# A change to a kernel

A Trainium2 kernel in Tile for eight cores. Each change is traced through the code before it is run; then its result is given, and at the end why.

## The inputs

From the reference program:

~~~python
D_MODEL = 1024
BATCH = 1
SEQ = 256
DEPTH = 2
A_HEADS = 8
A_HEAD_DIM = 64
A_ROT_DIM = A_HEAD_DIM // 4
A_WIDTH = A_HEADS * A_HEAD_DIM
MOBA_BLOCK = 256
MOBA_TOPK = 3
MOBA_Q_CHUNK = 16
B_HEADS = 8
B_NOPE_DIM = 64
B_ROPE_DIM = 32
B_QK_DIM = B_NOPE_DIM + B_ROPE_DIM
B_V_DIM = 64
B_WIDTH = B_HEADS * B_V_DIM
B_Q_RANK = 384
B_KV_RANK = 256
ATTN_Q_BLOCK = 128
ROPE_THETA = 500000.0
N_BRANCH = 2
EPS = 1e-6
NEG = -1e30
D_FF = 2816
N_EXPERTS = 8
EXPERT_TOPK = 2
N_DENSE = (DEPTH + 1) // 2
N_MOE = DEPTH // 2
IN_SPLITS = (A_WIDTH, A_WIDTH, A_WIDTH, B_Q_RANK, B_KV_RANK, B_ROPE_DIM, N_BRANCH * D_MODEL)
IN_WIDTH = sum(IN_SPLITS)
SPLIT_IDX = tuple(int(v) for v in np.cumsum(IN_SPLITS)[:-1])
kernel_name = "hybrid_moba_mla_gated_moe_block"
_drawn_inputs = setup_float32
def setup_float32(seed: int = 0) -> dict:
    key = jax.random.key(0)
    ks = jax.random.split(key, 24)
    f32 = jnp.float32
    def w(k, shape, fan_in):
        return jax.random.normal(k, shape, f32) * (fan_in ** -0.5)
    def g(k, shape):
        return 1.0 + 0.1 * jax.random.normal(k, shape, f32)
    return {
        "x": jax.random.normal(ks[0], (BATCH, SEQ, D_MODEL), f32),
        "attn_norm": g(ks[1], (DEPTH, D_MODEL)),
        "w_in": w(ks[2], (DEPTH, D_MODEL, IN_WIDTH), D_MODEL),
        "moba_q_norm": g(ks[3], (DEPTH, A_HEAD_DIM)),
        "moba_k_norm": g(ks[4], (DEPTH, A_HEAD_DIM)),
        "mla_cq_norm": g(ks[5], (DEPTH, B_Q_RANK)),
        "w_uq": w(ks[6], (DEPTH, B_Q_RANK, B_HEADS * B_QK_DIM), B_Q_RANK),
        "mla_ckv_norm": g(ks[7], (DEPTH, B_KV_RANK)),
        "w_ukv": w(ks[8], (DEPTH, B_KV_RANK, B_HEADS * (B_NOPE_DIM + B_V_DIM)), B_KV_RANK),
        "mla_q_norm": g(ks[9], (DEPTH, B_QK_DIM)),
        "mla_k_norm": g(ks[10], (DEPTH, B_QK_DIM)),
        "w_branch_a": w(ks[11], (DEPTH, A_WIDTH, D_MODEL), A_WIDTH),
        "w_branch_b": w(ks[12], (DEPTH, B_WIDTH, D_MODEL), B_WIDTH),
        "w_out": w(ks[13], (DEPTH, D_MODEL, D_MODEL), D_MODEL),
        "ffn_norm": g(ks[14], (DEPTH, D_MODEL)),
        "dense_w_gate_up": w(ks[15], (N_DENSE, D_MODEL, 2 * D_FF), D_MODEL),
        "dense_w_down": w(ks[16], (N_DENSE, D_FF, D_MODEL), D_FF),
        "router_w": w(ks[17], (N_MOE, D_MODEL, N_EXPERTS), D_MODEL),
        "expert_w_gate_up": w(ks[18], (N_MOE, N_EXPERTS, D_MODEL, 2 * D_FF), D_MODEL),
        "expert_w_down": w(ks[19], (N_MOE, N_EXPERTS, D_FF, D_MODEL), D_FF),
    }
def setup_float32(seed=0):
    import zlib
    import numpy as np
    out = dict(_drawn_inputs(seed))
    spreads = {}
    factors = {}
    for name, (base, spread) in spreads.items():
        noise = np.random.default_rng([zlib.crc32(name.encode()), seed]).standard_normal(out[name].shape)
        drawn = base * np.exp(spread * noise) if base else spread * noise
        out[name] = __import__('jax').numpy.asarray(drawn.astype(out[name].dtype))
    for name, factor in factors.items():
        out[name] = (out[name] * factor).astype(out[name].dtype)
    return out
def setup_inputs():
    return {k: jnp.asarray(v).astype(jnp.bfloat16) for k, v in setup_float32(0).items()}
~~~

## The kernel

This version passes the check below. Parts that the changes do not touch are left out, as marked.

~~~python
# ... lines 1 to 3 stand in the diff
from concourse.masks import make_identity
BF = mybir.dt.bfloat16
F32 = mybir.dt.float32
AF = mybir.ActivationFunctionType
ALU = mybir.AluOpType
AX = mybir.AxisListType
GROUPS = [list(range(8))]
EPS = 1e-6
NEG = -1e30
THETA = 500000.0
FA = (8, 8, 6)
ROWS = "R (b a) f -> S (R b) a f"
W8 = ("core_a", "core_b", "hbm")
def input_shard_spec():
    return {
        "w_uq": (None, None, W8),
        "w_ukv": (None, None, W8),
        "w_branch_a": (None, None, W8),
        "w_branch_b": (None, None, W8),
        "w_out": (None, None, W8),
        "dense_w_down": (None, None, W8),
        "expert_w_gate_up": (None, W8, None, None),
        "expert_w_down": (None, W8, None, None),
    }
def rope_consts(dim, rot, start):
    half = rot // 2
    inv = THETA ** (-np.arange(0, rot, 2, dtype=np.float32) / np.float32(rot))
    ang = np.arange(256, dtype=np.float32)[:, None] * inv[None, :].astype(np.float32)
    c, s = np.cos(ang), np.sin(ang)
    ct = np.ones((256, dim), np.float32)
    ct[:, start:start + half] = c
    ct[:, start + half:start + rot] = c
    st = np.concatenate([-s, s], axis=1).astype(np.float32)
    pack = lambda t: np.ascontiguousarray(t.reshape(2, 128, -1).transpose(1, 0, 2))
    return pack(ct), pack(st)
def kernel(tc, ins, outs):
    nc = tc.nc
    out = outs[0]
    with (
# ... lines 43 to 49 stand in the diff
    def __init__(self, tc, nc, ins, out, wp, ap, tp, pp):
        self.tc, self.nc, self.ins, self.out = tc, nc, ins, out
        self.wp, self.ap, self.tp, self.pp = wp, ap, tp, pp
        self.pid = nc.sync.partition_id()
    def ps(self, shape, dtype=F32):
        return self.pp.tile(shape, dtype, name="ps", tag="ps")
    def load_consts(self):
        nc, wp = self.nc, self.wp
        self.ident = wp.tile([128, 128], BF, name="ident")
        make_identity(nc, self.ident[:])
        self.identf = wp.tile([128, 128], F32, name="identf")
        nc.vector.tensor_copy(out=self.identf[:], in_=self.ident[:])
        self.onesf = wp.tile([128, 128], F32, name="onesf")
        nc.gpsimd.memset(self.onesf[:], 1.0)
        self.onesb = wp.tile([128, 128], BF, name="onesb")
        nc.gpsimd.memset(self.onesb[:], 1.0)
        self.mean1 = wp.tile([128, 1], BF, name="mean1")
# ... lines 67 to 72 stand in the diff
            nc.gpsimd.affine_select(
                out=self.mask[:, j, :], in_=self.mask[:, j, :], compare_op=ALU.is_ge,
                fill=NEG, base=j * 128, pattern=[[-1, 256]], channel_multiplier=1,
            )
        self.tri = wp.tile([128, 128], BF, name="tri")
        nc.gpsimd.memset(self.tri[:], 1.0)
        nc.gpsimd.affine_select(
            out=self.tri[:], in_=self.tri[:], compare_op=ALU.is_gt,
            fill=0.0, base=0, pattern=[[1, 128]], channel_multiplier=-1,
        )
        self.iota = wp.tile([128, 128], BF, name="iota")
        nc.gpsimd.iota(self.iota[:], pattern=[[1, 128]], base=0, channel_multiplier=0,
                       allow_small_or_imprecise_dtypes=True)
        parts, o = [], 0
        self.rope = {}
        for nm, dim, rot, start in (("a", 64, 16, 0), ("b", 96, 32, 64)):
            for nm2, arr in zip("cs", rope_consts(dim, rot, start)):
                n = arr.shape[1] * arr.shape[2]
                parts.append(arr.reshape(128, n))
# ... lines 92 to 98 stand in the diff
        self.rope = {k: t[:, a:a + n].rearrange("p (j d) -> p j d", j=2) for k, (a, n) in self.rope.items()}
        self.rope_load = lambda: nc.scalar.dma_start(out=t[:], in_=d[:, :])
    def dma(self, out, in_):
        i = self.nc.sync.dma_start(out=out, in_=in_)
        if self.after is not None:
            self.tc.add_manual_dep(i.ins, self.after.ins.name, mybir.DependencyInfo(mybir.DependencyClass.Sync, mybir.DependencyReason.DATA), reason="load order")
        return i
    def hook(self, name, inst):
        self.after = inst
        for f in self.plan.get(name, ()):
            f()
        self.after = None
    def load_x(self):
        nc, ap, x = self.nc, self.ap, self.ins["x"]
        self.x0 = ap.tile([128, 2, 1024], BF, name="x0", tag="x0")
        for j in range(2):
            nc.sync.dma_start(out=self.x0[:, j], in_=x[0, j * 128:(j + 1) * 128, :])
    def load_x0s(self):
        self.x0s = self.tp.tile([128, 2, 128], BF, name="x0s", tag="xtb")
        self.dma(self.x0s[:], self.ins["x"][0, :, bass.ds(self.pid * 128, 128)].rearrange("(j p) d -> p j d", p=128))
    def carve(self, l):
        t = self.wp.tile([128, 8192], BF, name=f"mix{l}", tag=f"mix{l}")
        o = 0
        d = {}
        for n, sz in (("zr", 640), ("qkv", 1792), ("g", 2048), ("uq", 288), ("ukv", 256), ("bra", 512), ("brb", 512), ("out", 1024)):
# ... lines 124 to 128 left out
        d["uq"] = d["uq"].rearrange("p (a c) -> p a c", a=3)
        d["ukv"] = d["ukv"].rearrange("p (a c) -> p a c", a=2)
# ... lines 131 to 135 left out
    def load_small(self, l, d, eng):
        nc, wp, ins = self.nc, self.wp, self.ins
        if l == 0:
            d["gnb"] = wp.tile([128, 8], BF, name="gn0")
            eng.dma_start(out=d["gnb"][:], in_=ins["attn_norm"][0].rearrange("(k p) -> p k", p=128))
        for key, n, src in (("guq", 3, "mla_cq_norm"), ("gukv", 2, "mla_ckv_norm")):
            d[key] = wp.tile([128, n], BF, name=f"{key}{l}")
            eng.dma_start(out=d[key][:], in_=ins[src][l].rearrange("(p a) -> p a", a=n))
        for nm, dim, qn, kn in (("a", 64, "moba_q_norm", "moba_k_norm"), ("b", 96, "mla_q_norm", "mla_k_norm")):
            g = d["qkn" + nm] = wp.tile([128, 2, dim], BF, name=f"g{nm}{l}")
            for i, n in enumerate((qn, kn)):
                eng.dma_start(out=g[:, i], in_=ins[n][l].partition_broadcast(128))
# ... lines 148 to 151 left out
    def load_u(self, l, d):
        self.dma(d["uq"], self.ins["w_uq"][l].rearrange("(p a) c -> p a c", a=3))
        self.dma(d["ukv"], self.ins["w_ukv"][l].rearrange("(p a) c -> p a c", a=2))
    def load_qkv(self, l, d):
        for i in range(3):
            self.win(l, d["qkv"][:, :, i * 64:(i + 1) * 64], bass.ds(self.pid * 64 + i * 512, 64), 64)
        self.win(l, d["qkv"][:, :, 192:224], slice(2176, 2208), 32)
# ... lines 159 to 165 left out
    def fold_u(self, d):
        for key, n, c in (("uq", 3, 96), ("ukv", 2, 128)):
            self.nc.gpsimd.tensor_tensor(out=d[key], in0=d[key], in1=d["g" + key][:].unsqueeze(2).to_broadcast([128, n, c]), op=ALU.mult)
    def permute_z(self, l, d):
        z = d["z"] = self.wp.tile([128, 8, 80], BF, name=f"wz{l}", tag="wz")
        z5 = z[:].rearrange("p k (b a) -> p k b a", a=5)
        for a in range(5):
            src = d["zr"][:, :, a:48:3] if a < 3 else d["zr"][:, :, 45 + a:80:2]
            self.nc.vector.tensor_copy(out=z5[:, :, :, a], in_=src)
    def tables(self, l, d):
        nc, wp = self.nc, self.wp
        for nm, dim, rot, start in (("a", 64, 16, 0), ("b", 96, 32, 64)):
            half = rot // 2
            g = d["qkn" + nm]
            C = wp.tile([128, 2, 2, dim], F32, name=f"C{nm}{l}", tag=f"C{nm}")
            S = wp.tile([128, 2, 2, rot], F32, name=f"S{nm}{l}", tag=f"S{nm}")
            for j in range(2):
                nc.gpsimd.tensor_tensor(out=C[:, j], in0=g[:], in1=self.rope[nm + "c"][:, j].unsqueeze(1).to_broadcast([128, 2, dim]), op=ALU.mult)
                for h in range(2):
                    o = start + (1 - h) * half
                    nc.gpsimd.tensor_tensor(out=S[:, j, :, h * half:(h + 1) * half], in0=g[:, :, o:o + half],
                                            in1=self.rope[nm + "s"][:, j, h * half:(h + 1) * half].unsqueeze(1).to_broadcast([128, 2, half]), op=ALU.mult)
            d["C" + nm], d["S" + nm] = C, S
    def load_wgu(self, d):
        d["gu"] = self.wp.tile([128, 8, 2, 352], BF, name="wgu", tag="wgu")
# ... lines 191 to 193 left out
    def load_wdn(self, d):
        d["dn"] = self.wp.tile([128, 22, 128], BF, name="wdn", tag="wdn")
# ... lines 196 to 200 left out
    def load_ffn_small(self, moe):
        nc, wp, ins = self.nc, self.wp, self.ins
        og = wp.tile([128, 4], BF, name="ogb")
        for i, v in enumerate((ins["ffn_norm"][0], ins["attn_norm"][1], ins["ffn_norm"][1])):
            nc.sync.dma_start(out=og[:, i:i + 1], in_=v[bass.ds(self.pid * 128, 128)].rearrange("(p c) -> p c", c=1))
        self.og = wp.tile([128, 3], F32, name="og")
        nc.vector.tensor_copy(out=self.og[:], in_=og[:, 0:3])
        rw = moe["rw"] = wp.tile([128, 8, 10], BF, name="rw")
        nc.sync.dma_start(out=rw[:, :, 0:8], in_=ins["router_w"][0].rearrange("(k p) e -> p k e", p=128))
        nc.sync.dma_start(out=rw[:, :, 8:9], in_=ins["router_w"][0, :, bass.ds(self.pid, 1)].rearrange("(k p) e -> p k e", p=128))
    def scale_res(self, i):
        self.xresg = self.tp.tile([128, 256], F32, name="xrg")
        self.nc.vector.tensor_scalar(out=self.xresg[:], in0=self.xres[:], scalar1=self.og[:, i:i + 1], scalar2=None, op0=ALU.mult)
    def load_gu(self, d, t0, n, tag=None):
        w = self.wp.tile([128, n, 8, 2, 256], BF, name=f"egu{t0}", tag=tag or f"egu{t0}")
        src = self.ins["expert_w_gate_up"][0, 0].rearrange("(k p) (i c) -> p k i c", p=128, i=2)
        for m in range(n):
            for i in range(2):
                self.dma(w[:, m, :, i], src[:, :, i, (t0 + m) * 256:(t0 + m + 1) * 256])
# ... lines 220 to 226 left out
    def bcast(self, dst, src, pattern):
        i = self.nsem
        self.nsem += 1
        inc = self.cc.remote_dma_broadcast_einops(dst, src, remote_sem=self.cc.sems[i], **pattern)
        self.cc.wait_inc(self.cc.sems[i], inc, acquire=[dst])
    def gather(self, name, src, pattern="R p f -> S p R f"):
        self.bcast(self.ag[name], src, dict(repeat=pattern, **({"sizes": {"b": 16}} if pattern == ROWS else {})))
# ... lines 234 to 239 left out
        self.tc.add_manual_dep(inst.ins, after.ins.name, mybir.DependencyInfo(mybir.DependencyClass.NoSync, mybir.DependencyReason.DATA), reason="order")
    def act(self, *a, **kw):
        i = self.nc.scalar.activation(*a, **kw)
        self.order(i, self.loaded)
        self.acts.append(i)
        return i
    def rsqrt(self, out, in_, scale=1.0, bias=0.0):
        self.act(out, in_, AF.Ln, scale=scale, bias=bias)
        self.act(out, out, AF.Exp, scale=-0.5)
    def token_stats(self, src):
        nc = self.nc
        ms = self.tp.tile([128, 2], F32, name="ms")
        nc.vector.tensor_reduce(out=ms[:], in_=src.rearrange("p r j -> p j r"), axis=AX.X, op=ALU.add)
        return self.finish_stats(ms)
    def finish_stats(self, ms):
        nc = self.nc
        mse = self.tp.tile([128, 2], F32, name="mse", bufs=2)
        nc.vector.tensor_scalar(out=mse[:], in0=ms[:], scalar1=EPS, scalar2=None, op0=ALU.add)
        r = self.tp.tile([128, 2], F32, name="r", bufs=2)
        self.rsqrt(r[:], mse[:])
        return mse, r
    def rbc(self, r):
        nc = self.nc
        ps = self.ps([128, 256])
        for j in range(2):
            dg = self.tp.tile([128, 128], F32, name="dg")
            nc.vector.tensor_scalar(out=dg[:], in0=self.identf[:], scalar1=r[:, j:j + 1], scalar2=None, op0=ALU.mult)
            nc.tensor.matmul(ps[:, j * 128:(j + 1) * 128], self.onesf[:], dg[:], start=True, stop=True)
# ... lines 268 to 304 stand in the diff
        nc.scalar.copy(out=PT[:, 2], in_=p1[:])
        p0 = self.ps([128, 2, 128])
# ... lines 307 to 317 stand in the diff
        for k in range(8):
            nc.tensor.matmul(pz[:], mix["z"][:, k], xT[:, k], start=(k == 0), stop=(k == 7))
        z = tp.tile([80, 256], BF, name="z")
        nc.vector.tensor_copy(out=z[:], in_=pz[:])
        self.gather(f"z{l}", z[:], ROWS)
        zq = tp.tile([80, 256], BF, name="zsq")
        nc.scalar.activation(zq[:], pz[:], AF.Square)
        pst = self.ps([128, 2, 2])
        for j in range(2):
            nc.tensor.matmul(pst[:, j], zq[:, j * 128:(j + 1) * 128], self.selc[:], start=True, stop=True)
        st = tp.tile([128, 4], F32, name="zst")
        ev = nc.vector.tensor_copy(out=st[:], in_=pst[:].rearrange("p a b -> p (a b)"))
        self.gather(f"s{l}", st[:])
        self.hook(f"s{l}", ev)
        mse, r = get_stats()
        e1 = tp.tile([128, 2], F32, name="e1")
        nc.vector.tensor_scalar(out=e1[:], in0=mse[:], scalar1=EPS, scalar2=None, op0=ALU.mult)
        pq = self.ps([128, 2, 256])
# ... lines 336 to 432 stand in the diff
            for a in range(4):
                nc.tensor.matmul(pb[:], mix["br" + n][:, a], self.ag[f"y{n}{l}"][:, a], start=(a == 0), stop=(a == 3))
            t = tp.tile([128, 256], F32, name="m" + n)
            nc.vector.tensor_tensor(out=t[:], in0=gt[:, i], in1=pb[:], op=ALU.mult)
            m.append(t)
        mg = tp.tile([128, 256], BF, name="mg")
# ... lines 439 to 444 stand in the diff
            nc.tensor.matmul(px[:], mix["out"][:, R], ma[:, R], start=(R == 0), stop=(R == 7))
        return self.residual(f"x{l}", px, 2 * l)
    def residual(self, name, px, gi):
        nc, tp = self.nc, self.tp
# ... lines 449 to 454 stand in the diff
        sq = tp.tile([128, 256], BF, name="xsq")
        nc.scalar.activation(sq[:], xr[:], AF.Square)
        if gi == 2:
            pr = self.ps([128, 2, 128], BF)
            for j in range(2):
                nc.tensor.transpose(pr[:, j], xb[:, j * 128:(j + 1) * 128], self.ident[:])
            xtb = tp.tile([128, 2, 128], BF, name="xtb")
            nc.vector.tensor_copy(out=xtb[:], in_=pr[:])
            self.gather("xtok", xtb[:], "R p j d -> S p j R d")
        ps = self.ps([128, 2])
        for j in range(2):
            nc.tensor.matmul(ps[:, j:j + 1], sq[:, j * 128:(j + 1) * 128], self.mean1[:], start=True, stop=True)
        st = tp.tile([128, 2], F32, name="xst")
        ev = nc.vector.tensor_copy(out=st[:], in_=ps[:])
        self.gather("t" + name, st[:])
        self.hook(name, ev)
        if gi < 2:
            self.scale_res(gi + 1)
        else:
            pr = self.ps([128, 2, 128])
# ... lines 475 to 477 left out
            nc.scalar.copy(out=self.xrt[:], in_=pr[:])
        return self.ag[name], lambda: self.token_stats(self.ag["t" + name])
    def ffn(self, xT, get_stats, w):
        nc, tp = self.nc, self.tp
        mse, r = get_stats()
        rb = None
        self.table("silu")
        o = 0
        for t, na in enumerate(FA):
            n = 16 * na
            pgu = self.ps([128, 2, 256])
            for i in range(2):
                for k in range(8):
                    lw = w["gu"][:, k, i, o * 16:(o + na) * 16]
                    nc.tensor.matmul(pgu[0:n, i], lw, xT[:, k], start=(k == 0), stop=(k == 7))
            if rb is None:
                rb = self.rbc(r)
            o += na
            g = tp.tile([128, 256], F32, name="fg", tag="m" + "aba"[t])
            nc.vector.tensor_tensor(out=g[0:n], in0=pgu[0:n, 0], in1=rb[0:n], op=ALU.mult)
            th = tp.tile([128, 256], BF, name="th", tag="P" + "aba"[t])
            self.act(th[0:n], g[0:n], AF.Silu)
            u = tp.tile([128, 256], BF, name="fu", tag="PT" + "aba"[t])
            nc.vector.tensor_tensor(out=u[0:n], in0=pgu[0:n, 1], in1=rb[0:n], op=ALU.mult)
            ac = tp.tile([128, 256], BF, name="ac", tag=("Ta", "Tb", "mg")[t])
# ... lines 503 to 508 stand in the diff
        for t, na in enumerate(FA):
            for a in range(na):
                nc.tensor.matmul(px[:], w["dn"][:, o], self.ag[f"f{t}"][:, a], start=(o == 0), stop=(o == 21))
                o += 1
        return self.residual("xf", px, 1)
    def moe(self, xT, get_stats, w):
        nc, tp = self.nc, self.tp
        xtok = self.ag["xtok"]
        pl = self.ps([128, 2, 9])
        for j in range(2):
            for k in range(8):
                nc.tensor.matmul(pl[:, j], xT[:, k, j * 128:(j + 1) * 128], w["rw"][:, k, 0:9], start=(k == 0), stop=(k == 7))
        mse, r = get_stats()
        top = tp.tile([128, 2, 8], F32, name="top")
        for j in range(2):
            nc.vector.max(out=top[:, j], in_=pl[:, j, 0:8])
        selb = tp.tile([128, 2], BF, name="selb")
        nc.vector.tensor_tensor(out=selb[:], in0=pl[:, :, 8], in1=top[:, :, 1], op=ALU.is_ge)
        ex = tp.tile([128, 2, 2], F32, name="ex")
        nc.vector.tensor_tensor(out=ex[:, :, 0], in0=pl[:, :, 8], in1=top[:, :, 0], op=ALU.subtract)
        nc.vector.tensor_tensor(out=ex[:, :, 1], in0=top[:, :, 1], in1=top[:, :, 0], op=ALU.subtract)
        for j in range(2):
            self.act(ex[:, j], ex[:, j], AF.Exp, scale=r[:, j:j + 1])
        den = tp.tile([128, 2], F32, name="den")
        nc.vector.tensor_scalar(out=den[:], in0=ex[:, :, 1], scalar1=1.0, scalar2=None, op0=ALU.add)
        nc.vector.reciprocal(out=den[:], in_=den[:])
        gate = tp.tile([128, 2], F32, name="gate")
        nc.vector.tensor_tensor(out=gate[:], in0=ex[:, :, 0], in1=den[:], op=ALU.mult)
        pos = self.ps([128, 2])
# ... lines 538 to 541 left out
        nc.vector.tensor_scalar(out=slot[:], in0=selb[:], scalar1=-1024.0, scalar2=1024.0, op0=ALU.mult, op1=ALU.add)
        nc.vector.tensor_tensor(out=slot[:], in0=slot[:], in1=pos[:], op=ALU.add)
        part = self.base["m"][:].rearrange("p (j d) -> p j d", j=2)
        self.expert(w, xtok, slot, r, gate, part)
        a2a = self.ag["a2a"]
        self.bcast(a2a, part.rearrange("p j (s d) -> p j s d", s=8), dict(rearrange="R p j S d -> S p R j d"))
        pf = self.ps([128, 256])
        for R in range(8):
            nc.tensor.matmul(pf[:], self.ident[:], a2a[:, R].rearrange("p j d -> p (j d)"), start=(R == 0), stop=(R == 7))
        fin = tp.tile([128, 2, 128], BF, name="fin")
        nc.vector.tensor_tensor(out=fin[:], in0=pf[:].rearrange("p (j d) -> p j d", j=2), in1=self.xrt[:], op=ALU.add)
        fa = self.ag["fin"]
        self.bcast(fa, fin[:], dict(repeat="R p j d -> S p j R d"))
        nc.sync.dma_start(out=self.out[0].rearrange("(j p) d -> p j d", p=128), in_=fa.rearrange("p j r d -> p j (r d)"))
    def expert(self, w, xtok, slot, r, gate, part):
        nc, tp = self.nc, self.tp
        C = 128
        selr = tp.tile([128, 2, C], BF, name="selr")
        selg = tp.tile([128, 2, C], BF, name="selg")
        for j in range(2):
            nc.vector.tensor_scalar(out=selr[:, j], in0=self.iota[:], scalar1=slot[:, j:j + 1], scalar2=r[:, j:j + 1], op0=ALU.is_equal, op1=ALU.mult)
            nc.vector.tensor_scalar(out=selg[:, j], in0=self.iota[:], scalar1=slot[:, j:j + 1], scalar2=gate[:, j:j + 1], op0=ALU.is_equal, op1=ALU.mult)
        h = tp.tile([128, 8, C], BF, name="hsel", tag="gt")
        for g in range(2):
            ph = self.ps([128, 4, C])
# ... lines 567 to 570 left out
            (nc.vector.tensor_copy if g else nc.scalar.copy)(out=h[:, g * 4:g * 4 + 4], in_=ph[:])
        pT = self.ps([C, 2, 128], BF)
        for j in range(2):
            nc.tensor.transpose(pT[:, j], selg[:, j], self.ident[:])
        sgT = tp.tile([C, 2, 128], BF, name="sgT")
        nc.scalar.copy(out=sgT[:], in_=pT[:])
        self.table("silu")
        act = self.wp.tile([128, 22, C], BF, name="eact", tag="wdn")
        for t in range(22):
            pgu = self.ps([128, 2, C])
# ... lines 581 to 583 left out
            th = tp.tile([128, C], F32, name="eth", bufs=3)
            self.act(th[:], pgu[:, 0], AF.Silu)
            nc.vector.tensor_tensor(out=act[:, t], in0=th[:], in1=pgu[:, 1], op=ALU.mult)
        py = [self.ps([C, 512]) for _ in range(2)]
        for t in range(22):
            for i in range(2):
                nc.tensor.matmul(py[i][:], act[:, t], w["dn"][t // 2][:, t % 2, i * 512:(i + 1) * 512], start=(t == 0), stop=(t == 21))
        y = tp.tile([C, 1024], BF, name="ey", tag="sq")
        nc.vector.tensor_copy(out=y[:, 0:512], in_=py[0][:])
        nc.scalar.copy(out=y[:, 512:1024], in_=py[1][:])
        for i in range(2):
            for j in range(2):
                po = self.ps([128, 512])
                nc.tensor.matmul(po[:], sgT[:, j], y[:, i * 512:(i + 1) * 512], start=True, stop=True)
                (nc.vector.tensor_copy if j else nc.scalar.copy)(out=part[:, j, i * 512:(i + 1) * 512], in_=po[:])
    def run(self):
        nc, tc, ap = self.nc, self.tc, self.ap
        self.load_consts()
        self.base = base = {n: ap.tile([128, 2048], BF, name="ag_" + n) for n in ("z", "ya", "yb", "m", "x")}
        st = ap.tile([128, 8, 4], F32, name="ag_s")
        tx = {n: ap.tile([128, 8, 2], F32, name="ag_t" + n) for n in ("x0", "xf", "x1")}
        self.ag = {"t" + n: t[:] for n, t in tx.items()}
        g3 = lambda n, rows=128: base[n][:].rearrange("p (r f) -> p r f", r=8)[0:rows]
        for l in "01":
            self.ag["z" + l] = g3("z")[:, 0:5]
            self.ag["s" + l] = st[:]
            self.ag["ya" + l] = g3("ya")[:, 0:4]
            self.ag["yb" + l] = g3("yb")[:, 0:4]
            self.ag["m" + l] = g3("m")
            self.ag["x" + l] = g3("x")
        for t, n in enumerate(("z", "ya", "yb")):
            self.ag[f"f{t}"] = g3(n)[:, 0:FA[t]]
        self.ag["xf"] = g3("x")
        self.ag["xtok"] = base["yb"][:].rearrange("p (j r d) -> p j r d", r=8, j=2)
# ... lines 618 to 625 stand in the diff
            dense, moe = {}, {"gu": [None] * 11, "dn": [None] * 11}
            gu = lambda t0, n=1, tag=None: lambda: self.load_gu(moe, t0, n, tag)
            dn = lambda pool, lo, n, tag=None: lambda: self.load_dn(moe, pool, lo, n, tag)
            self.plan = {
                "s0": [lambda: self.load_g(0, m0), lambda: self.load_bo(0, m0), lambda: self.load_ffn_small(moe), lambda: self.scale_res(0),
                       lambda: self.load_wgu(dense), lambda: self.load_small(1, m1, nc.sync)],
                "y0": [lambda: self.load_wdn(dense), lambda: self.load_z(1, m1)],
                "m0": [lambda: self.load_u(1, m1), lambda: self.load_qkv(1, m1)],
                "x0": [lambda: self.load_g(1, m1), lambda: self.load_bo(1, m1)],
                "f2": [gu(0)],
                "xf": [gu(1)],
                "s1": [gu(2, 2, "mix0"), gu(4)],
                "y1": [gu(5)],
                "m1": [gu(6)],
                "x1": [gu(7, 1, "wgu"), gu(8), gu(9), gu(10)] + [dn(self.wp, i, 1) for i in range(5)]
                      + [dn(ap, 5, 1, "xT0"), dn(ap, 6, 1, "x0"), dn(self.wp, 7, 4, "mix1")],
            }
            self.table("ln")
            self.load_x()
# ... lines 645 to 647 left out
            self.selc = self.wp.tile([80, 2], BF, name="selc")
            nc.vector.tensor_copy(out=self.selc[:], in_=self.selt[0:80])
# ... lines 650 to 655 left out
            xT = ap.tile([128, 8, 256], BF, name="xT0", tag="xT0")
            for j in range(2):
                pt = self.ps([128, 8, 128], BF)
                for k in range(8):
                    nc.tensor.transpose(pt[:, k], self.x0[:, j, k * 128:(k + 1) * 128], self.ident[:])
                v = xT[:, :, j * 128:(j + 1) * 128]
                n = 4 if j else 8
                nc.vector.tensor_tensor(out=v[:, 8 - n:], in0=pt[:, 8 - n:], in1=m0["gnb"][:, 8 - n:].unsqueeze(2).to_broadcast([128, n, 128]), op=ALU.mult)
                for k in range(8 - n):
                    nc.scalar.activation(v[:, k], pt[:, k], AF.Copy, scale=gnf[:, k:k + 1])
            self.fold_u(m0)
            pr = self.ps([128, 2, 128], BF)
            for j in range(2):
                nc.tensor.transpose(pr[:, j], self.x0s[:, j], self.ident[:])
# ... lines 670 to 672 left out
            x0q = self.tp.tile([128, 1024], BF, name="x0q", tag="gt")
            for j in range(2):
                nc.scalar.activation(x0q[:], self.x0[:, j], AF.Square, scale=1.0 / 32, accum_out=ms0[:, j:j + 1])
            self.tables(0, m0)
            x1, st1 = self.mixer(0, xT[:], lambda: self.finish_stats(ms0), m0)
# ... lines 678 to 683 left out
~~~

## The check

Each version is built for the chip and then run in the instruction-level simulator with its race detector on. The run must end, and the outputs must be finite and agree with the reference within bounds. A version can fail by a data race, a semaphore race, a deadlock, NaN or inf, wrong values, a read of memory that it has not written, or a refusal by the build. The simulator fills memory that was never written with NaN and refuses most reads of bytes that still belong to an earlier tile. Tile gives a tile its slot at its first write; tiles of one tag take their slots in the order in which the code first writes them, while other ready work may be reordered; a deadlock over slots is found when the kernel is built.

## Change 1, to the kernel above

~~~diff
--- before.py
+++ after.py
@@ -1,3 +1,4 @@
+import math
 import numpy as np
 import concourse.bass as bass
 from concourse import mybir
@@ -43,7 +44,7 @@
         tc.sbuf_pool(name="wt", bufs=1) as wp,
         tc.sbuf_pool(name="act", bufs=1) as ap,
         tc.sbuf_pool(name="tmp", bufs=1) as tp,
-        tc.psum_pool(name="ps", bufs=8) as pp,
+        tc.psum_pool(name="ps", bufs=7) as pp,
     ):
         Kernel(tc, nc, ins, out, wp, ap, tp, pp).run()
 class Kernel:
@@ -67,6 +68,8 @@
         nc.gpsimd.memset(self.mean1[:], 1.0 / 1024)
         self.epsc = wp.tile([128, 1], F32, name="epsc")
         nc.gpsimd.memset(self.epsc[:], EPS)
+        self.ln96 = wp.tile([128, 1], F32, name="ln96")
+        nc.gpsimd.memset(self.ln96[:], -math.log(96.0))
         self.mask = wp.tile([128, 2, 256], BF, name="mask")
         nc.gpsimd.memset(self.mask[:], 0.0)
         for j in range(2):
@@ -92,7 +95,7 @@
                 self.rope[nm + nm2] = (o, n)
                 o += n
         sel = (np.arange(128) % 5)[:, None] // 3 == np.arange(2)[None, :]
-        parts.append(sel.astype(np.float32))
+        parts.append(sel.astype(np.float32) / np.array([384.0, 256.0], np.float32))
         d = nc.inline_tensor(np.ascontiguousarray(np.concatenate(parts, axis=1)), name="rope")
         t = wp.tile([128, o + 2], F32, name="ropet")
         self.selt = t[:, o:o + 2]
@@ -268,37 +271,52 @@
         rb = self.tp.tile([128, 256], F32, name="rb")
         nc.scalar.copy(out=rb[:], in_=ps[:])
         return rb
-    def rotate(self, o, z, C, S, start, half):
+    def rotate(self, o, z, C, S, start, half, eng=None):
         nc = self.nc
-        n = z.shape[2]
-        t = self.tp.tile([128, 2, 2, 2 * half], F32, name=f"rt{half}")
-        nc.vector.tensor_tensor(out=o, in0=z, in1=C, op=ALU.mult)
+        eng = eng or nc.vector
+        n, dim, end = z.shape[2], z.shape[3], start + 2 * half
+        t = self.tp.tile([128, 2, 2, 2, 2 * half], F32, name=f"rt{half}")
+        if dim > 2 * half:
+            p = slice(0, start) if start else slice(end, dim)
+            eng.tensor_tensor(out=o[:, :, :, p], in0=z[:, :, :, p], in1=C[:, :, :, p], op=ALU.mult)
+        eng.tensor_tensor(out=t[:, 0, :, 0:n], in0=z[:, :, :, start:end], in1=C[:, :, :, start:end], op=ALU.mult)
         for h in range(2):
             s = start + (1 - h) * half
-            nc.vector.tensor_tensor(out=t[:, :, 0:n, h * half:(h + 1) * half], in0=z[:, :, :, s:s + half], in1=S[:, :, :, h * half:(h + 1) * half], op=ALU.mult)
-        nc.vector.tensor_tensor(out=o[:, :, :, start:start + 2 * half], in0=o[:, :, :, start:start + 2 * half], in1=t[:, :, 0:n], op=ALU.add)
-    def attend(self, q, k, v, rq, dim, name):
+            eng.tensor_tensor(out=t[:, 1, :, 0:n, h * half:(h + 1) * half], in0=z[:, :, :, s:s + half], in1=S[:, :, :, h * half:(h + 1) * half], op=ALU.mult)
+        eng.tensor_tensor(out=o[:, :, :, start:end], in0=t[:, 0, :, 0:n], in1=t[:, 1, :, 0:n], op=ALU.add)
+    def attend(self, q, k, v, rq, dim, name, dk, y):
         nc, tp = self.nc, self.tp
         T = tp.tile([dim, 4, 128], BF, name=f"T{name}")
         for i, src in enumerate((q, k)):
-            pt = self.ps([dim, 2, 128], BF)
+            pt = self.ps([dim, 2, 128], F32 if i and dk else BF)
             for j in range(2):
-                nc.tensor.transpose(pt[:, j], src[:, j, :], self.ident[:])
+                if i and dk:
+                    nc.tensor.matmul(pt[:, j], src[:, j, :], dk[:, j], start=True, stop=True)
+                else:
+                    nc.tensor.transpose(pt[:, j], src[:, j, :], self.ident[:])
             (nc.vector.tensor_copy if i else nc.scalar.copy)(out=T[:, 2 * i:2 * i + 2], in_=pt[:])
+        yield
+        sc = [None, None]
+        for j in (1, 0):
+            n = 128 * (j + 1)
+            sc[j] = self.ps([128, 256])
+            nc.tensor.matmul(sc[j][:, 0:n], self.ident[:], self.mask[:, j, 0:n], start=True, stop=False)
+            nc.tensor.matmul(sc[j][:, 0:n], T[:, j], T[:, 2:3 + j].rearrange("p j k -> p (j k)"), start=False, stop=True)
+        yield
         D = tp.tile([128, 2, 128], BF, name=f"D{name}")
         P = tp.tile([128, 2, 256], BF, name=f"P{name}")
         sm = tp.tile([128, 2], F32, name=f"sm{name}")
         nm = tp.tile([128, 2], F32, name=f"nm{name}")
         for j in (1, 0):
             n = 128 * (j + 1)
-            sc = self.ps([128, 256])
-            nc.tensor.matmul(sc[:, 0:n], self.ident[:], self.mask[:, j, 0:n], start=True, stop=False)
-            nc.tensor.matmul(sc[:, 0:n], T[:, j], T[:, 2:3 + j].rearrange("p j k -> p (j k)"), start=False, stop=True)
-            nc.vector.tensor_reduce(out=nm[:, j:j + 1], in_=sc[:, 0:n], axis=AX.X, op=ALU.max, negate=True)
+            nc.vector.tensor_reduce(out=nm[:, j:j + 1], in_=sc[j][:, 0:n], axis=AX.X, op=ALU.max, negate=True)
             nc.vector.tensor_tensor(out=nm[:, j:j + 1], in0=nm[:, j:j + 1], in1=rq[:, j:j + 1], op=ALU.mult)
-            self.act(P[:, j, 0:n], sc[:, 0:n], AF.Exp, bias=nm[:, j:j + 1], scale=rq[:, j:j + 1], accum_out=sm[:, j:j + 1])
+            self.act(P[:, j, 0:n], sc[j][:, 0:n], AF.Exp, bias=nm[:, j:j + 1], scale=rq[:, j:j + 1], accum_out=sm[:, j:j + 1])
+        yield
+        for j in (1, 0):
             nc.vector.reciprocal(out=sm[:, j:j + 1], in_=sm[:, j:j + 1])
             nc.vector.tensor_scalar(out=D[:, j], in0=self.ident[:], scalar1=sm[:, j:j + 1], scalar2=None, op0=ALU.mult)
+        yield
         PT = tp.tile([128, 3, 128], BF, name=f"PT{name}")
         p1 = self.ps([128, 128])
         nc.tensor.matmul(p1[:], P[:, 1, 128:256], D[:, 1], start=True, stop=True)
@@ -307,11 +325,16 @@
         nc.tensor.matmul(p0[:, 1], P[:, 1, 0:128], D[:, 1], start=True, stop=True)
         nc.tensor.matmul(p0[:, 0], P[:, 0, 0:128], D[:, 0], start=True, stop=True)
         nc.vector.tensor_copy(out=PT[:, 0:2], in_=p0[:])
+        yield
         py = self.ps([64, 256])
         nc.tensor.matmul(py[:], v[:, 0, :], PT[:, 0:2].rearrange("p j k -> p (j k)"), start=True, stop=False)
         nc.tensor.matmul(py[:, 128:256], v[:, 1, :], PT[:, 2], start=False, stop=True)
-        y = tp.tile([64, 256], BF, name="y" + name)
-        return y, nc.scalar.copy(out=y[:], in_=py[:])
+        self.ev = nc.scalar.copy(out=y, in_=py[:])
+        yield
+    def warm(self, src, n):
+        k = src.shape[0]
+        for i in range(n):
+            self.nc.tensor.matmul(self.wps[:], src[:, 0:128], src[:, 0:256], start=True, stop=True)
     def mixer(self, l, xT, get_stats, mix):
         nc, tp = self.nc, self.tp
         pz = self.ps([80, 256])
@@ -336,97 +359,108 @@
         for j in range(2):
             for k in range(8):
                 nc.tensor.matmul(pq[:, j, 0:224], xT[:, k, j * 128:(j + 1) * 128], mix["qkv"][:, k], start=(k == 0), stop=(k == 7))
+        za, sa = self.ag[f"z{l}"], self.ag[f"s{l}"]
+        pkv = self.ps([128, 2, 128])
+        for j in range(2):
+            for a in range(2):
+                nc.tensor.matmul(pkv[:, j], za[:, 3 + a, j * 128:(j + 1) * 128], mix["ukv"][:, a], start=(a == 0), stop=(a == 1))
+        pq2 = self.ps([128, 2, 1, 96])
+        for j in range(2):
+            for a in range(3):
+                nc.tensor.matmul(pq2[:, j, 0], za[:, a, j * 128:(j + 1) * 128], mix["uq"][:, a], start=(a == 0), stop=(a == 2))
+        pg = self.ps([128, 2, 256])
+        def gate_mm(i):
+            for k in range(8):
+                nc.tensor.matmul(pg[:, i], mix["g"][:, k, i], xT[:, k], start=(k == 0), stop=(k == 7))
+        sqa = tp.tile([128, 2, 2, 64], F32, name="sqa")
+        nc.scalar.activation(sqa[:].rearrange("p j i d -> p j (i d)"), pq[:, :, 0:128], AF.Square)
+        sqk = tp.tile([128, 2, 64], F32, name="sqk")
+        nc.scalar.activation(sqk[:], pkv[:, :, 0:64], AF.Square)
+        sqq = tp.tile([128, 2, 96], F32, name="sqq")
+        nc.scalar.activation(sqq[:], pq2[:, :, 0], AF.Square)
         zkr = tp.tile([128, 2, 1, 32], F32, name="zkr")
         nc.vector.tensor_tensor(out=zkr[:, :, 0], in0=pq[:, :, 192:224], in1=r[:].unsqueeze(2).to_broadcast([128, 2, 32]), op=ALU.mult)
-        sqr = tp.tile([128, 2, 32], F32, name="sqr")
-        pre = tp.tile([128, 2], F32, name="pre")
-        nc.vector.tensor_tensor(out=sqr[:], in0=zkr[:, :, 0], in1=zkr[:, :, 0], op=ALU.mult)
-        nc.vector.tensor_reduce(out=pre[:], in_=sqr[:], axis=AX.X, op=ALU.add)
-        nc.vector.tensor_scalar(out=pre[:], in0=pre[:], scalar1=1.0 / 96, scalar2=EPS, op0=ALU.mult, op1=ALU.add)
         rkr = tp.tile([128, 2, 1, 32], F32, name="rkr")
-        self.rotate(rkr[:], zkr[:], mix["Cb"][:, :, 1:2, 64:96], mix["Sb"][:, :, 1:2], 0, 16)
-        sqa = tp.tile([128, 2, 2, 64], F32, name="sqa")
-        nc.scalar.activation(sqa[:].rearrange("p j i d -> p j (i d)"), pq[:, :, 0:128], AF.Square)
+        self.rotate(rkr[:], zkr[:], mix["Cb"][:, :, 1:2, 64:96], mix["Sb"][:, :, 1:2], 0, 16, nc.gpsimd)
+        A = tp.tile([128, 2, 2], F32, name="Am")
+        nc.vector.tensor_reduce(out=A[:].rearrange("p j c -> p (j c)"), in_=sa.rearrange("p r c -> p c r"), axis=AX.X, op=ALU.add)
+        nc.vector.tensor_tensor(out=A[:], in0=A[:], in1=e1[:].unsqueeze(2).to_broadcast([128, 2, 2]), op=ALU.add)
+        lnA = tp.tile([128, 2], F32, name="lnA")
+        self.act(lnA[:], A[:, :, 1], AF.Ln)
+        skv = tp.tile([128, 2], F32, name="skv")
+        self.act(skv[:], lnA[:], AF.Exp, scale=-0.5)
+        s96 = tp.tile([128, 2], F32, name="s96")
+        self.act(s96[:], lnA[:], AF.Exp, scale=-1.0, bias=self.ln96[:])
         ss = tp.tile([128, 2, 2], F32, name="ssa")
         nc.vector.tensor_reduce(out=ss[:].rearrange("p i j -> p j i"), in_=sqa[:], axis=AX.X, op=ALU.add)
         nc.vector.scalar_tensor_tensor(out=ss[:], in0=e1[:].unsqueeze(1).to_broadcast([128, 2, 2]), scalar=64.0, in1=ss[:], op0=ALU.mult, op1=ALU.add)
         rq = tp.tile([128, 2, 2], F32, name="rqa")
         self.rsqrt(rq[:], ss[:])
-        oa = tp.tile([128, 2, 2, 64], F32, name="oa")
+        oa = tp.tile([128, 2, 2, 64], BF, name="oa")
         self.rotate(oa[:], pq[:, :, 0:128].rearrange("p j (i d) -> p j i d", i=2), mix["Ca"][:], mix["Sa"][:], 0, 8)
-        qa = tp.tile([128, 2, 64], BF, name="qa")
-        nc.scalar.copy(out=qa[:], in_=oa[:, :, 0])
-        ka = tp.tile([128, 2, 64], BF, name="ka")
-        for j in range(2):
-            nc.vector.tensor_scalar(out=ka[:, j], in0=oa[:, j, 1], scalar1=rq[:, 1, j:j + 1], scalar2=8.0, op0=ALU.mult, op1=ALU.mult)
+        dk = tp.tile([128, 2, 128], BF, name="dk")
+        for j in range(2):
+            nc.vector.tensor_scalar(out=dk[:, j], in0=self.ident[:], scalar1=rq[:, 1, j:j + 1], scalar2=8.0, op0=ALU.mult, op1=ALU.mult)
         va = tp.tile([128, 2, 64], BF, name="va")
-        for j in range(2):
-            nc.scalar.activation(va[:, j], pq[:, j, 128:192], AF.Copy, scale=r[:, j:j + 1])
-        ya, _ = self.attend(qa[:], ka[:], va[:], rq[:, 0], 64, "a")
-        self.gather(f"ya{l}", ya[:], ROWS)
-        pg = self.ps([128, 2, 256])
-        for i in range(2):
-            for k in range(8):
-                nc.tensor.matmul(pg[:, i], mix["g"][:, k, i], xT[:, k], start=(k == 0), stop=(k == 7))
-        rb = self.rbc(r)
-        za, sa = self.ag[f"z{l}"], self.ag[f"s{l}"]
-        mz = tp.tile([128, 2, 2], F32, name="mz")
-        nc.vector.tensor_reduce(out=mz[:].rearrange("p j c -> p (j c)"), in_=sa.rearrange("p r c -> p c r"), axis=AX.X, op=ALU.add)
-        A = tp.tile([128, 2, 2], F32, name="Am")
-        for c, n in ((0, 384), (1, 256)):
-            nc.vector.scalar_tensor_tensor(out=A[:, :, c], in0=mz[:, :, c], scalar=1.0 / n, in1=e1[:], op0=ALU.mult, op1=ALU.add)
-        skv = tp.tile([128, 2], F32, name="skv")
-        self.rsqrt(skv[:], A[:, :, 1])
-        s96 = tp.tile([128, 2], F32, name="s96")
-        nc.vector.scalar_tensor_tensor(out=s96[:], in0=skv[:], scalar=1.0 / 96, in1=skv[:], op0=ALU.mult, op1=ALU.mult)
-        eq = tp.tile([128, 2], F32, name="eq")
-        nc.vector.tensor_scalar(out=eq[:], in0=A[:, :, 0], scalar1=EPS, scalar2=None, op0=ALU.mult)
-        pkv = self.ps([128, 2, 128])
-        for j in range(2):
-            for a in range(2):
-                nc.tensor.matmul(pkv[:, j], za[:, 3 + a, j * 128:(j + 1) * 128], mix["ukv"][:, a], start=(a == 0), stop=(a == 1))
-        pq2 = self.ps([128, 2, 1, 96])
-        for j in range(2):
-            for a in range(3):
-                nc.tensor.matmul(pq2[:, j, 0], za[:, a, j * 128:(j + 1) * 128], mix["uq"][:, a], start=(a == 0), stop=(a == 2))
-        sqk = tp.tile([128, 2, 64], F32, name="sqk")
-        nc.scalar.activation(sqk[:], pkv[:, :, 0:64], AF.Square)
+        ya = tp.tile([64, 256], BF, name="ya")
+        yb = tp.tile([64, 256], BF, name="yb")
+        ga = self.attend(oa[:, :, 0], oa[:, :, 1], va[:], rq[:, 0], 64, "a", dk, ya[:])
+        gate_mm(0)
         ssk = tp.tile([128, 2], F32, name="ssk")
         nc.vector.tensor_reduce(out=ssk[:], in_=sqk[:], axis=AX.X, op=ALU.add)
         nc.vector.tensor_tensor(out=ssk[:], in0=ssk[:], in1=s96[:], op=ALU.mult)
-        nc.vector.tensor_tensor(out=ssk[:], in0=ssk[:], in1=pre[:], op=ALU.add)
+        sqr = tp.tile([128, 2, 32], F32, name="sqr")
+        pre = tp.tile([128, 2], F32, name="pre")
+        nc.vector.tensor_tensor(out=sqr[:], in0=zkr[:, :, 0], in1=zkr[:, :, 0], op=ALU.mult)
+        nc.vector.tensor_reduce(out=pre[:], in_=sqr[:], axis=AX.X, op=ALU.add)
+        nc.vector.scalar_tensor_tensor(out=ssk[:], in0=pre[:], scalar=1.0 / 96, in1=ssk[:], op0=ALU.mult, op1=ALU.add)
         w = tp.tile([128, 2], F32, name="wb")
-        self.rsqrt(w[:], ssk[:])
+        self.rsqrt(w[:], ssk[:], bias=self.epsc[:])
+        next(ga)
         kg = tp.tile([128, 2, 64], F32, name="kg")
         nc.vector.tensor_tensor(out=kg[:], in0=pkv[:, :, 0:64], in1=mix["Cb"][:, :, 1, 0:64], op=ALU.mult)
-        sqq = tp.tile([128, 2, 96], F32, name="sqq")
-        nc.scalar.activation(sqq[:], pq2[:, :, 0], AF.Square)
-        qf = tp.tile([128, 2, 1, 96], F32, name="qfb")
-        self.rotate(qf[:], pq2[:], mix["Cb"][:, :, 0:1], mix["Sb"][:, :, 0:1], 64, 16)
-        qb = tp.tile([128, 2, 96], BF, name="qb")
-        nc.scalar.copy(out=qb[:], in_=qf[:, :, 0])
         wk = tp.tile([128, 2], F32, name="wk")
         nc.vector.tensor_tensor(out=wk[:], in0=w[:], in1=skv[:], op=ALU.mult)
         kb = tp.tile([128, 2, 96], BF, name="kb")
         nc.vector.tensor_tensor(out=kb[:, :, 0:64], in0=kg[:], in1=wk[:].unsqueeze(2).to_broadcast([128, 2, 64]), op=ALU.mult)
         nc.vector.tensor_tensor(out=kb[:, :, 64:96], in0=rkr[:, :, 0], in1=w[:].unsqueeze(2).to_broadcast([128, 2, 32]), op=ALU.mult)
+        qb = tp.tile([128, 2, 1, 96], BF, name="qb")
+        self.rotate(qb[:], pq2[:], mix["Cb"][:, :, 0:1], mix["Sb"][:, :, 0:1], 64, 16)
         ssq = tp.tile([128, 2], F32, name="ssq")
         nc.vector.tensor_reduce(out=ssq[:], in_=sqq[:], axis=AX.X, op=ALU.add)
-        nc.vector.scalar_tensor_tensor(out=ssq[:], in0=eq[:], scalar=96.0, in1=ssq[:], op0=ALU.mult, op1=ALU.add)
+        nc.vector.scalar_tensor_tensor(out=ssq[:], in0=A[:, :, 0], scalar=96.0 * EPS, in1=ssq[:], op0=ALU.mult, op1=ALU.add)
         rqb = tp.tile([128, 2], F32, name="rqb")
+        vb = tp.tile([128, 2, 64], BF, name="vb")
+        gb = self.attend(qb[:, :, 0], kb[:], vb[:], rqb[:], 96, "b", None, yb[:])
+        next(ga)
+        next(gb)
         self.rsqrt(rqb[:], ssq[:])
-        vb = tp.tile([128, 2, 64], BF, name="vb")
-        for j in range(2):
+        next(ga)
+        next(gb)
+        gate_mm(1)
+        next(ga)
+        next(gb)
+        for j in range(2):
+            nc.scalar.activation(va[:, j], pq[:, j, 128:192], AF.Copy, scale=r[:, j:j + 1])
             nc.scalar.activation(vb[:, j], pkv[:, j, 64:128], AF.Copy, scale=skv[:, j:j + 1])
-        yb, ev = self.attend(qb[:], kb[:], vb[:], rqb[:], 96, "b")
+        next(ga)
+        next(gb)
+        next(ga)
+        self.gather(f"ya{l}", ya[:], ROWS)
+        next(gb)
+        rb = self.rbc(r)
+        next(gb)
         self.gather(f"yb{l}", yb[:], ROWS)
-        self.hook(f"y{l}", ev)
+        self.hook(f"y{l}", self.ev)
+        self.warm(yb[:], 6)
         gt = tp.tile([128, 2, 256], F32, name="gt")
-        nc.vector.tensor_tensor(out=gt[:], in0=pg[:], in1=rb[:].unsqueeze(1).to_broadcast([128, 2, 256]), op=ALU.mult)
-        nc.vector.tensor_scalar(out=gt[:], in0=gt[:], scalar1=-40.0, scalar2=None, op0=ALU.max)
-        self.act(gt[:], gt[:], AF.Exp, scale=-1.0)
-        self.act(gt[:], gt[:], AF.Ln, bias=1.0)
-        self.act(gt[:], gt[:], AF.Exp, scale=-1.0)
+        for i in range(2):
+            nc.vector.tensor_tensor(out=gt[:, i], in0=pg[:, i], in1=rb[:], op=ALU.mult)
+            nc.vector.tensor_scalar(out=gt[:, i], in0=gt[:, i], scalar1=-40.0, scalar2=None, op0=ALU.max)
+        for i in range(2):
+            self.act(gt[:, i], gt[:, i], AF.Exp, scale=-1.0)
+            self.act(gt[:, i], gt[:, i], AF.Ln, bias=1.0)
+            self.act(gt[:, i], gt[:, i], AF.Exp, scale=-1.0)
         m = []
         for i, n in enumerate(("a", "b")):
             pb = self.ps([128, 256])
@@ -439,6 +473,7 @@
         ev = nc.vector.tensor_tensor(out=mg[:], in0=m[0][:], in1=m[1][:], op=ALU.add)
         self.gather(f"m{l}", mg[:], ROWS)
         self.hook(f"m{l}", ev)
+        self.warm(mg[:], 6)
         px = self.ps([128, 256])
         ma = self.ag[f"m{l}"]
         for R in range(8):
@@ -449,6 +484,7 @@
         xb = tp.tile([128, 256], BF, name="xb")
         nc.vector.scalar_tensor_tensor(out=xb[:], in0=px[:], scalar=self.og[:, gi:gi + 1], in1=self.xresg[:], op0=ALU.mult, op1=ALU.add)
         self.gather(name, xb[:])
+        self.warm(xb[:], 4)
         xr = tp.tile([128, 256], F32, name="xr", bufs=2)
         nc.vector.tensor_tensor(out=xr[:], in0=px[:], in1=self.xres[:], op=ALU.add)
         self.xres = xr
@@ -503,6 +539,7 @@
             ev = nc.vector.tensor_tensor(out=ac[0:n], in0=th[0:n], in1=u[0:n], op=ALU.mult)
             self.gather(f"f{t}", ac[0:n], ROWS)
         self.hook("f2", ev)
+        self.warm(ac[:], 5)
         self.table("ln")
         px = self.ps([128, 256])
         o = 0
@@ -618,8 +655,10 @@
         self.ag["a2a"] = base["z"][:].rearrange("p (r j d) -> p r j d", r=8, j=2)
         self.ag["fin"] = base["ya"][:].rearrange("p (j r d) -> p j r d", r=8, j=2)
         self.nsem = 0
+        self.wps = self.pp.tile([128, 256], F32, name="wps", bufs=1)
         self.acts = []
-        with tc.collective(replica_groups=GROUPS, shared_outs=[t[:] for t in (*base.values(), *tx.values(), st)], sems=len(self.ag)) as cc:
+        E = mybir.EngineType
+        with tc.manual_schedule(engines={E.PE, E.Activation, E.DVE, E.Pool}), tc.collective(replica_groups=GROUPS, shared_outs=[t[:] for t in (*base.values(), *tx.values(), st)], sems=len(self.ag)) as cc:
             self.cc = cc
             self.after = None
             m0, m1 = self.carve(0), self.carve(1)
~~~

### Trace

1. Diff, in order.
   - Import: `math`.
   - Pools: tag `ps` goes from 8 to 7 banks.
   - Constants: `ln96` is new, and the `sel` columns are divided by 384 and 256.
   - `rotate`: takes `eng`, gets a larger tile `rt{half}`, and writes its parts separately.
   - `attend`: becomes a generator with six yields, a `dk` route for k, and an output `y`.
   - `warm`: dummy matmuls into `wps`.
   - `mixer`: reordered; `oa` becomes BF, `qa`, `ka`, `qf`, `mz` and `eq` are removed, and the gate goes by halves.
   - `warm` calls: on `yb`, `mg`, `xb` and `ac`.
   - `run`: `wps` with `bufs=1`, and `manual_schedule` over PE, Activation, DVE and Pool.

2. PSUM count: 7 banks of `ps` plus one of `wps` is 8 banks, the number the Trainium skill's PSUM page gives per partition. `wps` [128,256] F32 is 1 KiB, padded to one bank. The total fits.

3. SBUF.
   - Growth: `rt8` +256 B, `rt16` +512 B, `dk` 512 B, `ln96` and `lnA` a few bytes.
   - Shrinkage: `oa` 512 B, `qa` and `ka` 256 B each, `qf` 768 B, and `mz` and `eq` as well.
   - The net change is downward.

4. `rotate` shapes.
   - Branch a: z is [128,2,2,64], start 0, half 8, end 16, p = 16:64. `t[:, 0, :, 0:2]` is [128,2,2,16].
   - Query of b: start 64, half 16, end 96, p = 0:64, n = 1.
   - `rkr`: dim 32 equals 2*half, so the pass-through is skipped and 0:32 is written by the final add.
   - Every element of `o` is written in each case. The Pool call reads `zkr`, `Cb` and `Sb`, all SBUF tiles, so Pool touches no PSUM. Its `rt16` is taken again by the `qb` rotation on DVE, which waits for Pool's last read; Pool waits only for the earlier `zkr` on DVE. No circle forms.

5. Do the `next` calls match the yields? The yields follow T, scores, exp, D, PT and y.
   - `ga`: one call after `w`, one before the `rqb` rsqrt, one after it, one after `gate_mm(1)`, then two after the v copies, with the gather of `ya` following the sixth.
   - `gb`: T, scores, exp, D, PT and y in turn; the sixth call stands just before the `yb` gather.
   - `va` and `vb` are written before the y stages that read them. `rqb` is written by `rsqrt` before `gb`'s third call reads it. `wk`, `kb` and `qb` precede `gb`'s first call. Each read follows its writer in code order.

6. Can seven `ps` slots deadlock when PE keeps code order?
   - Before `ga`'s first stage, `pq`, `pkv`, `pq2` and `pg` are live; two `pt` make 6.
   - `ga`'s scores follow: with the `pt` released, 4 + 2 = 6.
   - `gb`'s first stage wants two `pt`. `pq2` is last read by the `qb` rotation, already earlier on DVE, so `pq`, `pkv`, `pg`, two `sc` and two `pt` make 7.
   - `gb`'s scores need the `pt` evacuated, and those copies are earlier on ACT and DVE.
   - Later, `pq` and `pkv` end at the v copies, before `p1` and `p0`.
   - Each release depends on instructions earlier in code order, so this part has no cycle.

7. PSUM bits. `gate_mm(1)` uses `start=True` in the bank that holds finished `pg[:, 0]`. The Trainium skill's PSUM page says `first_mm` clears bits over the bank, not data; the first half is complete and is not added to again. In `py`, the first matmul writes all 256 columns with start, and the second adds on 128:256. The values hold.

8. Arithmetic.
   - `dk` is a diagonal matrix, and the matmul gives k transposed with each token scaled by rq*8, matching the old `ka`.
   - `s96` = exp(-ln A - ln 96) = 1/(96A), which equals skv²/96.
   - EPS moved from `pre` into the `rsqrt` bias `epsc`, which is the same sum.
   - `selc` now carries 1/n, replacing the removed 1/n scaling. In BF 1/384 rounds by about 0.2 percent, which `ssq` renormalises for q apart from the eps term.
   - No gross change.

9. `warm`: `k = src.shape[0]` is computed and never used. It reads `src[:, 0:128]` and `src[:, 0:256]` over all partitions of the argument. So each call's argument must be written on every partition.
   - `yb` is [64,256], and `nc.scalar.copy(out=y, in_=py[:])` fills 64 by 256.
   - `mg` is [128,256], filled by the add.
   - `xb` is [128,256], filled by the `scalar_tensor_tensor`.
   - `wps` is written only by PE, in order, and read by nobody.

10. The fourth call, `self.warm(ac[:], 5)`, stands after the loop over `FA = (8, 8, 6)`.
   - t = 0: na 8, n = 128. t = 1: n = 128. t = 2: na 6, n = 96.
   - After the loop `ac` is the third tile, `tp.tile([128, 256], BF, name="ac", tag="mg")`. Its only writer is `nc.vector.tensor_tensor(out=ac[0:n], ...)` with n = 96, partitions 0 to 95.
   - The hunk shows every line from that write to the `warm` call; the others are the gather of `ac[0:n]` and the hook. Hook `f2` runs `gu(0)`, which loads `egu0`.
   - Does something else fill partitions 96 to 127? No line does. The gather sends only 0:96.

11. What lies in those bytes? Pool `tp` has `bufs=1`, and tag `mg` is the slot of `mg = tp.tile([128, 256], BF, name="mg")`, written in `mixer(0)` over all 128 partitions. When `ac` takes the slot at its first write, 96 to 127 still hold the old `mg`. The matmul `matmul(self.wps[:], src[:, 0:128], src[:, 0:256])` takes both operands over K = 128 and so reads those rows. The check refuses most reads of bytes that still belong to an earlier tile. That the result in `wps` is never used does not help, because the read itself is refused.

12. The remaining place is `manual_schedule`. Its effect on left-out lines (table loading, layer 1's `fold_u` and `tables`) cannot be traced; in the printed lines consumers follow producers.

13. Weighing. The read of `ac[96:128]` occurs on every schedule in the dense feed-forward after layer 0, and no printed line writes those rows. A build-time cycle through unseen lines is only possible. Forecast: the run stops at the first warm matmul on `ac`, on a read of another tile's data.

Verdict before the run: it reads memory that it has not written, or goes out of bounds (chance of passing: 4 in 100).

### Result

The version read memory that it had not written, or went out of bounds.

~~~text
concourse.bass_interp.WorkerFailure: Worker process crashed during simulation: 1 (exit code 1), 2 (exit code 1), 3 (exit code 1), 4 (exit code 1), 5 (exit code 1), 6 (exit code 1), 7 (exit code 1), 8 (exit code 1)
Worker 1 raised RuntimeError: Attempt to read data for sbuf tensor ac_722 (id: 137) accessed memory that's potentially conflicting with
- mg_559 (line 472, id: 110)
(The other workers' errors are in this exception's `raised`, and on stderr.)
~~~

## Trying a fix

Steps 10 and 11 found this fault. Worker 1's `ac_722` is the third `ac`; `mg_559`, created at line 472, is the earlier holder of tag `mg`. The change's `self.warm(ac[:], 5)` set it off. The argument must stop at the 96 written partitions; the other `warm` arguments are full.

~~~diff
--- before.py
+++ after.py
@@ -540,5 +540,5 @@
             self.gather(f"f{t}", ac[0:n], ROWS)
         self.hook("f2", ev)
-        self.warm(ac[:], 5)
+        self.warm(ac[0:n], 5)
         self.table("ln")
         px = self.ps([128, 256])
~~~

After the loop `n` is still 96, so both operands of each warm matmul cover partitions 0 to 95, all written by the `tensor_tensor`. The output stays 128 by 256, K falls to 96, and no tile, bank or byte is added. The build already succeeded with this order. The remaining risk is a second fault in the final feed-forward or layer 1, which the stop hid, or values outside the bounds. Chance of passing: 90 in 100.

The patched version passed the check.

The pass confirms that the built version completes with `ac[0:n]`, dense feed-forward and layer 1 included; the patched version was not run on a chip. The patch cures the read, adds no order, and gives up 32 contraction rows in five dummy matmuls. The try says "The argument must stop at the 96 written partitions": that is one way; writing rows 96 to 127 as well would also supply the need. No other printed `warm` call needs mending.

## Why change 1 failed

The deciding rule, that most reads of bytes that still belong to an earlier tile are refused, comes from the check as stated at the top. Before the change the printed lines kept to it: the write of `ac` and its gather both name `ac[0:n]`, so the unwritten rows of the shorter last trip were out of reach. 

By the printed code a chip would not be harmed: the stale rows reach only `wps`, which no printed line reads, so only the checker objects. No chip run was made.

The trace in hindsight. The forecast was right. Steps 10 and 11 decided it.

One false clause, step 4: "Pool waits only for the earlier `zkr` on DVE". In layer 1 Pool's first write of `rt16` must also wait for layer 0's `qb` rotation on DVE to finish with that single slot, and that of `rkr` for layer 0's `kb` product. Both come earlier in code order, so no circle follows.

Recounts hold: 7 + 1 banks, six calls of each generator, a peak of 7 `ps` tiles in the part that step 6 follows.

Step 12 left the schedule open, resting on left-out lines. The patched version keeps `manual_schedule` and passes, so no deadlock stood behind the fault. It also keeps the rounded 1/384 of step 8, and its outputs stay within the bounds.

To carry over. When any instruction is added that reads a tile, compare the bytes it reads, partitions and columns, with those that earlier lines have written in that same tile. A final loop trip with a shorter chunk is a place to look, and so is a tag that reuses an older tile's slot; a result that nobody reads does not excuse the read.
